# First full version of the two-layer trunk: Winograd-form split-fp32 projections, differential attention and bidirectional retention, with hand-ordered engines and shared SBUF slots

A Trainium2 kernel in Tile, reviewed for correctness before it was run.

## The reference

~~~python
import math
import jax, jax.numpy as jnp
from jax import lax
import numpy as np
D_MODEL = 1024
BATCH = 1
SEQ = 512
DEPTH = 2
DEC_BATCH = 1
DEC_SEQ = 512
PAST_LEN = 128
N_MIXERS = 2
EXPAND = 2
D_INNER = EXPAND * D_MODEL
N_HEADS = 8
DA_HEAD_DIM = D_INNER // (2 * N_HEADS)
DA_V_DIM = 2 * DA_HEAD_DIM
DA_QK_WIDTH = 2 * N_HEADS * DA_HEAD_DIM
DA_IN = 2 * DA_QK_WIDTH + 2 * D_INNER
ROPE_THETA = 10000.0
Q_BLOCK = 128
RET_QK_DIM = D_MODEL // N_HEADS
RET_V_DIM = D_INNER // N_HEADS
RET_QK_WIDTH = N_HEADS * RET_QK_DIM
RET_IN = 2 * RET_QK_WIDTH + 2 * D_INNER
RET_CHUNK = 128
RET_ROT_BASE = 10000.0
N_ATTN_LAYERS = (DEPTH + 1) // 2
N_RET_LAYERS = DEPTH // 2
NORM_EPS = 1e-6
SUBLN_EPS = 1e-5
kernel_name = "diffattn_retnet_bidir_encoder"
def rms_norm(x, g, eps):
    xf = x.astype(jnp.float32)
    y = xf * lax.rsqrt(jnp.mean(xf * xf, axis=-1, keepdims=True) + eps)
    return (y * g.astype(jnp.float32)).astype(x.dtype)
def rotary_half(x):
    S, d = x.shape[1], x.shape[-1]
    inv = ROPE_THETA ** (-jnp.arange(0, d, 2, dtype=jnp.float32) / d)
    ang = jnp.arange(S, dtype=jnp.float32)[:, None] * inv[None, :]
    cos = jnp.cos(ang)[None, :, None, :].astype(x.dtype)
    sin = jnp.sin(ang)[None, :, None, :].astype(x.dtype)
    x1, x2 = x[..., : d // 2], x[..., d // 2:]
    return jnp.concatenate([x1 * cos - x2 * sin, x2 * cos + x1 * sin], axis=-1)
def retention_rotate(x):
    S, d = x.shape[1], x.shape[-1]
    angle = 1.0 / (RET_ROT_BASE ** jnp.linspace(0.0, 1.0, d // 2, dtype=jnp.float32))
    ang = jnp.arange(S, dtype=jnp.float32)[:, None] * angle[None, :]
    cos = jnp.cos(ang)[None, :, None, :].astype(x.dtype)
    sin = jnp.sin(ang)[None, :, None, :].astype(x.dtype)
    xp = x.reshape(*x.shape[:-1], d // 2, 2)
    x0, x1 = xp[..., 0], xp[..., 1]
    return jnp.stack([x0 * cos - x1 * sin, x1 * cos + x0 * sin], axis=-1).reshape(x.shape)
def diff_attention(h, w_in, lq1, lk1, lq2, lk2, subln_g, w_out, lambda_init):
    B, S, _ = h.shape
    proj = h @ w_in
    q, k, v, gate = jnp.split(proj, [DA_QK_WIDTH, 2 * DA_QK_WIDTH, 2 * DA_QK_WIDTH + D_INNER], axis=-1)
    q = rotary_half(q.reshape(B, S, 2 * N_HEADS, DA_HEAD_DIM)) * (DA_HEAD_DIM ** -0.5)
    k = rotary_half(k.reshape(B, S, 2 * N_HEADS, DA_HEAD_DIM))
    v = v.reshape(B, S, N_HEADS, DA_V_DIM)
    f32 = jnp.float32
    lam = (jnp.exp(jnp.sum(lq1.astype(f32) * lk1.astype(f32)))
           - jnp.exp(jnp.sum(lq2.astype(f32) * lk2.astype(f32))) + lambda_init)
    n_blk = S // Q_BLOCK
    q_blocks = q.reshape(B, n_blk, Q_BLOCK, 2 * N_HEADS, DA_HEAD_DIM).transpose(1, 0, 2, 3, 4)
    def block(qi):
        s = jnp.einsum('bqhd,bkhd->bhqk', qi, k).astype(f32)
        p = jax.nn.softmax(s, axis=-1).reshape(B, N_HEADS, 2, Q_BLOCK, S)
        a = (p[:, :, 0] - lam * p[:, :, 1]).astype(v.dtype)
        return jnp.einsum('bhqk,bkhe->bqhe', a, v)
    o = lax.map(block, q_blocks)
    o = o.transpose(1, 0, 2, 3, 4).reshape(B, S, N_HEADS, DA_V_DIM)
    o = rms_norm(o, subln_g, SUBLN_EPS) * (1.0 - lambda_init)
    o = o.reshape(B, S, D_INNER) * jax.nn.silu(gate)
    return o @ w_out
def retention_direction(q, k, v, log_g, include_diag):
    B, S, H, dk = q.shape
    dv = v.shape[-1]
    C = RET_CHUNK
    n_chunk = S // C
    dt = q.dtype
    idx = jnp.arange(C, dtype=jnp.float32)
    diff = idx[:, None] - idx[None, :]
    mask = (diff >= 0) if include_diag else (diff > 0)
    intra = jnp.where(mask[None], jnp.exp(jnp.where(mask, diff, 0.0)[None] * log_g[:, None, None]), 0.0).astype(dt)
    q_decay = jnp.exp((idx + 1.0)[:, None] * log_g[None, :]).astype(dt)
    k_decay = jnp.exp((C - 1.0 - idx)[:, None] * log_g[None, :]).astype(dt)
    chunk_decay = jnp.exp(C * log_g).astype(dt)
    def to_chunks(t):
        return t.reshape(B, n_chunk, C, H, t.shape[-1]).transpose(1, 0, 2, 3, 4)
    def step(state, inp):
        qc, kc, vc = inp
        scores = jnp.einsum('bqhd,bkhd->bhqk', qc, kc) * intra[None]
        o = (jnp.einsum('bhqk,bkhe->bqhe', scores, vc)
             + jnp.einsum('bqhd,bhde->bqhe', qc * q_decay[None, :, :, None], state))
        state = (state * chunk_decay[None, :, None, None]
                 + jnp.einsum('bkhd,bkhe->bhde', kc * k_decay[None, :, :, None], vc))
        return state, o
    state0 = jnp.zeros((B, H, dk, dv), dt)
    _, o = lax.scan(step, state0, (to_chunks(q), to_chunks(k), to_chunks(v)))
    return o.transpose(1, 0, 2, 3, 4).reshape(B, S, H, dv)
def bidir_retention(h, w_in, decay_fwd, decay_bwd, subln_g, w_out):
    B, S, _ = h.shape
    proj = h @ w_in
    q, k, v, gate = jnp.split(proj, [RET_QK_WIDTH, 2 * RET_QK_WIDTH, 2 * RET_QK_WIDTH + D_INNER], axis=-1)
    q = retention_rotate(q.reshape(B, S, N_HEADS, RET_QK_DIM))
    k = retention_rotate(k.reshape(B, S, N_HEADS, RET_QK_DIM)) * (RET_QK_DIM ** -0.5)
    v = v.reshape(B, S, N_HEADS, RET_V_DIM)
    log_g_f = -jnp.exp(decay_fwd.astype(jnp.float32))
    log_g_b = -jnp.exp(decay_bwd.astype(jnp.float32))
    o_f = retention_direction(q, k, v, log_g_f, True)
    o_b = jnp.flip(retention_direction(jnp.flip(q, 1), jnp.flip(k, 1), jnp.flip(v, 1), log_g_b, False), 1)
    o = rms_norm(o_f + o_b, subln_g, SUBLN_EPS)
    o = o.reshape(B, S, D_INNER) * jax.nn.silu(gate)
    return o @ w_out
def trunk(x, norm_g, da_w_in, da_lambda_q1, da_lambda_k1, da_lambda_q2, da_lambda_k2,
          da_subln_g, da_w_out, ret_w_in, ret_decay_fwd, ret_decay_bwd, ret_subln_g,
          ret_w_out, final_norm_g):
    for i in range(DEPTH):
        h = rms_norm(x, norm_g[i], NORM_EPS)
        j = i // N_MIXERS
        if i % N_MIXERS == 0:
            lambda_init = 0.8 - 0.6 * math.exp(-0.3 * i)
            x = x + diff_attention(h, da_w_in[j], da_lambda_q1[j], da_lambda_k1[j], da_lambda_q2[j],
                                   da_lambda_k2[j], da_subln_g[j], da_w_out[j], lambda_init)
        else:
            x = x + bidir_retention(h, ret_w_in[j], ret_decay_fwd[j], ret_decay_bwd[j],
                                    ret_subln_g[j], ret_w_out[j])
    return rms_norm(x, final_norm_g, NORM_EPS)
def setup_inputs(seed: int = 0) -> dict:
    key = jax.random.key(seed)
    ks = jax.random.split(key, 16)
    f32 = jnp.float32
    base_decay = jnp.log(-jnp.log1p(-(2.0 ** (-5.0 - jnp.arange(N_HEADS, dtype=f32)))))
    return {
        "x_prompt": jax.random.normal(ks[0], (BATCH, SEQ, D_MODEL), f32),
        "x_sample": jax.random.normal(ks[1], (DEC_BATCH, DEC_SEQ, D_MODEL), f32),
        "norm_g": 1.0 + 0.02 * jax.random.normal(ks[2], (DEPTH, D_MODEL), f32),
        "da_w_in": jax.random.normal(ks[3], (N_ATTN_LAYERS, D_MODEL, DA_IN), f32) * D_MODEL ** -0.5,
        "da_lambda_q1": 0.1 * jax.random.normal(ks[4], (N_ATTN_LAYERS, DA_HEAD_DIM), f32),
        "da_lambda_k1": 0.1 * jax.random.normal(ks[5], (N_ATTN_LAYERS, DA_HEAD_DIM), f32),
        "da_lambda_q2": 0.1 * jax.random.normal(ks[6], (N_ATTN_LAYERS, DA_HEAD_DIM), f32),
        "da_lambda_k2": 0.1 * jax.random.normal(ks[7], (N_ATTN_LAYERS, DA_HEAD_DIM), f32),
        "da_subln_g": 1.0 + 0.02 * jax.random.normal(ks[8], (N_ATTN_LAYERS, DA_V_DIM), f32),
        "da_w_out": jax.random.normal(ks[9], (N_ATTN_LAYERS, D_INNER, D_MODEL), f32) * D_INNER ** -0.5,
        "ret_w_in": jax.random.normal(ks[10], (N_RET_LAYERS, D_MODEL, RET_IN), f32) * D_MODEL ** -0.5,
        "ret_decay_fwd": base_decay[None] + 0.1 * jax.random.normal(ks[11], (N_RET_LAYERS, N_HEADS), f32),
        "ret_decay_bwd": base_decay[None] + 0.1 * jax.random.normal(ks[12], (N_RET_LAYERS, N_HEADS), f32),
        "ret_subln_g": 1.0 + 0.02 * jax.random.normal(ks[13], (N_RET_LAYERS, RET_V_DIM), f32),
        "ret_w_out": jax.random.normal(ks[14], (N_RET_LAYERS, D_INNER, D_MODEL), f32) * D_INNER ** -0.5,
        "final_norm_g": 1.0 + 0.02 * jax.random.normal(ks[15], (D_MODEL,), f32),
    }
def reference(x_prompt, x_sample, norm_g, da_w_in, da_lambda_q1, da_lambda_k1, da_lambda_q2,
              da_lambda_k2, da_subln_g, da_w_out, ret_w_in, ret_decay_fwd, ret_decay_bwd,
              ret_subln_g, ret_w_out, final_norm_g):
    y_prompt = trunk(x_prompt, norm_g, da_w_in, da_lambda_q1, da_lambda_k1, da_lambda_q2, da_lambda_k2,
                     da_subln_g, da_w_out, ret_w_in, ret_decay_fwd, ret_decay_bwd, ret_subln_g,
                     ret_w_out, final_norm_g)
    y_sample = trunk(x_sample, norm_g, da_w_in, da_lambda_q1, da_lambda_k1, da_lambda_q2, da_lambda_k2,
                     da_subln_g, da_w_out, ret_w_in, ret_decay_fwd, ret_decay_bwd, ret_subln_g,
                     ret_w_out, final_norm_g)
    return (y_prompt, y_sample)
_drawn_inputs = setup_inputs
def setup_inputs(seed=0):
    import zlib
    import numpy as np
    out = dict(_drawn_inputs(seed))
    spreads = {}
    factors = {'da_lambda_q1': 6.61, 'da_subln_g': 5.263, 'ret_subln_g': 5.626, 'final_norm_g': 2.862}
    for name, (base, spread) in spreads.items():
        noise = np.random.default_rng([zlib.crc32(name.encode()), seed]).standard_normal(out[name].shape)
        drawn = base * np.exp(spread * noise) if base else spread * noise
        out[name] = __import__('jax').numpy.asarray(drawn.astype(out[name].dtype))
    for name, factor in factors.items():
        out[name] = (out[name] * factor).astype(out[name].dtype)
    return out
~~~

## The kernel

A first version; none has passed the check yet.

The kernel runs both sequences through one differential-attention layer and one retention layer. Each input projection is a seven-product Winograd scheme over 2x2 blocks, and each of its fp32 operands is split into a high and a low float32r part that go through three matmul passes. Attention and retention are software pipelines with PE, DVE and ACT in hand-written order. The output projection of each head is fed in as small "fill" steps between the stages of the next tiles. Twenty-eight single-buffered 4 KiB slots are reused from phase to phase so that everything fits in SBUF.

~~~python
import itertools
import math
from contextlib import ExitStack
import concourse.bass as bass
import concourse.tile as tile
from concourse import mybir
from concourse._compat import with_exitstack
F32 = mybir.dt.float32
F32R = mybir.dt.float32r
AF = mybir.ActivationFunctionType
ALU = mybir.AluOpType
AX = mybir.AxisListType
P = 128
S = 512
D = 1024
KT = D // P
NT = S // P
NH = 8
NG = 2
DI = 2048
SC = P ** -0.5
EPS = 1e-6
SUB_EPS = 1e-5
LAMBDA_INIT = 0.8 - 0.6 * math.exp(-0.3 * 0)
MAN = [mybir.EngineType.PE, mybir.EngineType.DVE, mybir.EngineType.Activation]
PASSES = ((0, 0), (0, 1), (1, 0))
WS_BUFS = 7
B_OF = dict(P1="B11", P2="B21", P5="T1", P6="T2", P3="B22", P7="T3", P4="T4")
B_SLOT = dict(B11=0, B21=4, T1=8, T2=12, B22=16, T3=20, T4=24)
BANK_OF = dict(P1="x", P6="x", P7="x", P4="x", P5="z", P3="z", P2="y")
OPENS = ("P1", "P5", "P2")
@with_exitstack
def trunk_kernel(
    ctx: ExitStack,
    tc: tile.TileContext,
    x_prompt, x_sample, norm_g, da_w_in, lq1, lk1, lq2, lk2, da_subln_g, da_w_out,
    ret_w_in, decay_fwd, decay_bwd, ret_subln_g, ret_w_out, final_norm_g,
    rope_tab, rot_tab, ident_in, dist_in,
    y_prompt, y_sample,
):
    nc = tc.nc
    xs = (x_prompt, x_sample)
    ys = (y_prompt, y_sample)
    cp = ctx.enter_context(tc.tile_pool(name="cp", bufs=1))
    wk = ctx.enter_context(tc.tile_pool(name="wk", bufs=2))
    pj = ctx.enter_context(tc.tile_pool(name="pj", bufs=3, space=bass.MemoryType.PSUM))
    sc = ctx.enter_context(tc.tile_pool(name="sc", bufs=1, space=bass.MemoryType.PSUM))
    dr = ctx.enter_context(tc.tile_pool(name="dr", bufs=1, space=bass.MemoryType.DRAM))
    cnt = [0]
    def nm(s):
        cnt[0] += 1
        return f"{s}_{cnt[0]}"
    def slot(i, shape, dt=F32, name="b"):
        return cp.tile(shape, dt, tag=f"b{i}", name=nm(name))
    def ws_t(shape):
        return wk.tile(shape, F32R, tag="ws", name=nm("ws"), bufs=WS_BUFS)
    def raw_t(shape):
        return wk.tile(shape, F32, tag="raw", name=nm("raw"), bufs=4)
    def st_t(shape, name="st"):
        return wk.tile(shape, F32, tag="st", name=nm(name), bufs=3)
    def c_t(name="c"):
        return wk.tile([P, S], F32, tag="c", name=nm(name), bufs=4)
    def e_t(name="e"):
        return wk.tile([P, S], F32, tag="e", name=nm(name), bufs=6)
    def m_t(name="m"):
        return wk.tile([P, S], F32, tag="m", name=nm(name), bufs=4)
    def os_t(dt=F32R, name="os"):
        return wk.tile([P, 2, S], dt, tag="os", name=nm(name), bufs=3)
    BUFS = dict(pj=3, sc=2, o=2, tp=1)
    def bank(tag, name=None):
        pool = pj if tag == "pj" else sc
        return pool.tile([P, S], F32, tag=tag, name=nm(name or tag), bufs=BUFS[tag])
    def col(n=1, tag="col", bufs=2):
        return wk.tile([P, n], F32, tag=tag, name=nm(tag), bufs=bufs)
    def dram(shape, name):
        return dr.tile(shape, F32, tag=name, name=name)
    def run(gen):
        for _ in gen:
            pass
    def step(gen, n=1):
        for _ in range(n):
            next(gen, None)
    ident = cp.tile([P, P], F32, tag="ident", name="ident")
    nc.sync.dma_start(ident, ident_in)
    ones = cp.tile([P, P], F32, tag="ones", name="ones")
    nc.vector.memset(ones, 1.0)
    mhalf = cp.tile([P, NT], F32, tag="mhalf", name="mhalf")
    nc.vector.memset(mhalf, -0.5)
    rows = cp.tile([P, P], F32, tag="rows", name="rows")
    nc.scalar.dma_start(rows[0:16, :], norm_g.rearrange("l (k p) -> (l k) p", p=P))
    nc.scalar.dma_start(rows[16:18, :], da_subln_g.rearrange("l (k p) -> (l k) p", p=P))
    nc.scalar.dma_start(rows[18:20, :], ret_subln_g.rearrange("l (k p) -> (l k) p", p=P))
    nc.scalar.dma_start(rows[20:28, :], final_norm_g.rearrange("(k p) -> k p", p=P))
    gcol = cp.tile([P, 28], F32, tag="gcol", name="gcol")
    def gains():
        gps = bank("tp", "gps")
        nc.tensor.transpose(gps[:, 0:28], rows[0:28, :], ident[0:28, 0:28])
        nc.vector.tensor_copy(gcol[:, 0:16], gps[:, 0:16])
        nc.vector.tensor_scalar(gcol[:, 16:18], gps[:, 16:18], 8.0 * (1.0 - LAMBDA_INIT), None, op0=ALU.mult)
        nc.vector.tensor_scalar(gcol[:, 18:20], gps[:, 18:20], 8.0, None, op0=ALU.mult)
        nc.vector.tensor_copy(gcol[:, 20:28], gps[:, 20:28])
    def gain(layer, k):
        return gcol[:, layer * KT + k:layer * KT + k + 1]
    def load_tab(tab):
        c = cp.tile([P, S], F32, tag="cos", name=nm("cos"))
        s = cp.tile([P, S], F32, tag="sin", name=nm("sin"))
        nc.sync.dma_start(c, tab[0])
        nc.sync.dma_start(s, tab[1])
        return c, s
    def hi_of(dst, src):
        nc.scalar.copy(dst, src)
    def lo_of(dst, src, hi, eng=None):
        (eng or nc.vector).tensor_tensor(dst, src, hi.bitcast(F32), op=ALU.subtract)
    Bop = {}
    def make_b(layer, source):
        def split(name, k, src, pool):
            t = slot(B_SLOT[name] + k, [P, 2, S], F32R, name)
            hi_of(t[:, 0, :], src)
            lo_of(t[:, 1, :], src, t[:, 0, :], nc.gpsimd if pool else nc.vector)
            Bop[name, k] = t
        def sub(out, a, b, pool=False):
            (nc.gpsimd if pool else nc.vector).tensor_tensor(out, a, b, op=ALU.subtract)
        two = [os_t(F32, "h") for _ in range(3)]
        h11 = [two[k // 2][:, k % 2, :] for k in range(4)]
        h12 = [two[2][:, 0, :], two[2][:, 1, :], e_t("h"), e_t("h")]
        h21 = [m_t("h") for _ in range(4)]
        for k in range(4):
            source(0, k, h11[k])
            split("B11", k, h11[k], k % 2)
            yield
        for k in range(4):
            source(0, 4 + k, h21[k])
            split("B21", k, h21[k], k % 2)
            yield
        for k in range(4):
            source(1, k, h12[k])
            sub(h11[k], h12[k], h11[k])
            split("T1", k, h11[k], k % 2)
            yield
        for k in range(4):
            h22 = e_t("h")
            source(1, 4 + k, h22)
            sub(h11[k], h22, h11[k])
            split("T2", k, h11[k], k % 2)
            split("B22", k, h22, 1 - k % 2)
            sub(h12[k], h22, h12[k])
            yield
        for k in range(4):
            split("T3", k, h12[k], k % 2)
            yield
        for k in range(4):
            sub(h21[k], h21[k], h11[k])
            split("T4", k, h21[k], k % 2)
            yield
    class Unit:
        def __init__(self, w, c0, kind, done, view=None):
            self.w, self.c0, self.kind, self.done = w, c0, kind, done
            self.view = view or (lambda r, i: r[:, :, i * P:(i + 1) * P])
            self.wide = kind == "wide"
            self.n_ws = 2 if self.wide else 1
            self.ops, self.x, self.s = {}, {}, {}
            self.banks = {}
        def load(self):
            def one(khalf, c0):
                r = raw_t([P, 4, 256])
                nc.sync.dma_start(r, self.w[khalf * S:(khalf + 1) * S, c0:c0 + 256].rearrange("(k p) c -> p k c", p=P))
                return r
            if self.wide:
                for i, k in ((0, 0), (0, 1), (1, 0), (1, 1)):
                    self.x[i, k] = one(k, self.c0 + 256 * i)
            else:
                for k in range(2):
                    r = one(k, self.c0)
                    for i in range(2):
                        self.x[i, k] = self.view(r, i)
        def like(self, t):
            if self.wide or len(self.x[0, 0].shape) == 3:
                return t
            return t.rearrange("p k (j i) -> p k j i", j=2)
        def prep(self, op):
            if not self.x:
                self.load()
            x = self.x
            n = 256 if self.wide else P
            def combine(a, b, fn):
                t = self.like(st_t([P, 4, n]))
                nc.vector.tensor_tensor(t, a, b, op=fn)
                return t
            if op == "P1":
                src = x[0, 0]
            elif op == "P2":
                src = x[0, 1]
            elif op == "P4":
                src = x[1, 1]
            elif op == "P5":
                src = self.s[1] = combine(x[1, 0], x[1, 1], ALU.add)
            elif op == "P6":
                src = self.s[2] = combine(self.s[1], x[0, 0], ALU.subtract)
            elif op == "P3":
                src = combine(x[0, 1], self.s[2], ALU.subtract)
            else:
                src = combine(x[0, 0], x[1, 0], ALU.subtract)
            if self.wide:
                hi, lo = ws_t([P, 4, n]), ws_t([P, 4, n])
            else:
                s = ws_t([P, 2, 4, n])
                hi, lo = s[:, 0], s[:, 1]
            hi_of(self.like(hi), src)
            lo_of(self.like(lo), src, self.like(hi), nc.gpsimd if op in ("P2", "P6", "P7") else nc.vector)
            self.ops[op] = (hi, lo)
        def product(self, op):
            which = BANK_OF[op]
            n_banks = 2 if self.wide else 1
            if op in OPENS:
                self.banks[which] = [bank(dict(x="pj", z="sc", y="o")[which], which) for _ in range(n_banks)]
            a, b = self.ops.pop(op), B_OF[op]
            last = op in ("P4", "P3", "P2")
            if not self.wide:
                ps = self.banks[which][0]
                for k in range(4):
                    for i, (u, v) in enumerate(PASSES):
                        nc.tensor.matmul(
                            ps, a[u][:, k, :], Bop[b, k][:, v, :], start=(op in OPENS and k == 0 and i == 0),
                            stop=(k == 3 and i == 2), skip_group_check=True)
                return
            for t in range(NT):
                ps = self.banks[which][t // 2][:, (t % 2) * 256:(t % 2) * 256 + 256]
                for k in range(4):
                    for i, (u, v) in enumerate(PASSES):
                        nc.tensor.matmul(
                            ps, Bop[b, k][:, v, t * P:(t + 1) * P], a[u][:, k, :],
                            start=(op in OPENS and t % 2 == 0 and k == 0 and i == 0),
                            stop=(k == 3 and i == 2), skip_group_check=True)
        def evac(self, op, bulk):
            n = 2 if self.wide else 1
            X, Z, Y = (self.banks.get(q) for q in "xzy")
            s = self.s
            if op == "P1":
                s["c1"] = [c_t() for _ in range(n)]
                for u in range(n):
                    nc.scalar.copy(s["c1"][u], X[u])
            elif op == "P2":
                s["e11"] = [e_t() for _ in range(n)]
                for u in range(n):
                    nc.vector.tensor_tensor(s["e11"][u], Y[u], s["c1"][u], op=ALU.add)
            elif op == "P5":
                s["c5"] = [c_t() for _ in range(n)]
                for u in range(n):
                    nc.scalar.copy(s["c5"][u], Z[u])
            elif op == "P6":
                s["c2"] = [c_t() for _ in range(n)]
                for u in range(n):
                    nc.scalar.copy(s["c2"][u], X[u])
            elif op == "P3":
                s["e12"] = [e_t() for _ in range(n)]
                for u in range(n):
                    nc.vector.tensor_tensor(s["e12"][u], Z[u], s["c2"][u], op=ALU.add)
                self.done(bulk, 0, 1, [(t, u) for u, t in enumerate(s["e12"])], s)
            elif op == "P7":
                s["e22"] = [e_t() for _ in range(n)]
                for u in range(n):
                    nc.vector.tensor_tensor(s["e22"][u], X[u], s["c5"][u], op=ALU.add)
                self.done(bulk, 1, 1, [(t, u) for u, t in enumerate(s["e22"])], s)
            else:
                self.done(bulk, 0, 0, [(t, u) for u, t in enumerate(s["e11"])], s)
                self.done(bulk, 1, 0, [(t, u) for u, t in enumerate(X)], s)
    def rot_done(dst, tab, scaled):
        cos, sin = tab
        def mul(out, a, t):
            if scaled:
                nc.vector.scalar_tensor_tensor(out, a, SC, t, op0=ALU.mult, op1=ALU.mult)
            else:
                nc.vector.tensor_tensor(out, a, t, op=ALU.mult)
        def store(g, i, r):
            o = os_t()
            def parts():
                hi_of(o[:, 0, :], r)
                lo_of(o[:, 1, :], r, o[:, 0, :], nc.gpsimd)
                for j in range(2):
                    nc.sync.dma_start(dst[g][j, i * 64:(i + 1) * 64], o[j * 64:(j + 1) * 64].bitcast(F32))
            return parts
        def done(bulk, i, g, tiles, s):
            if i == 0:
                s["b0", g] = tiles[0][0]
                return
            a, b = s["b0", g], tiles[0][0]
            m1, m2, m3 = m_t(), m_t(), m_t()
            def second():
                mul(m2, b, sin)
                mul(m3, b, cos)
            def first():
                mul(m1, a, cos)
                nc.gpsimd.tensor_tensor(m1, m1, m2, op=ALU.subtract)
            def other():
                mul(m2, a, sin)
                nc.gpsimd.tensor_tensor(m3, m3, m2, op=ALU.add)
            if g == 0:
                second()
            else:
                bulk.append(second)
            bulk.append(first)
            bulk.append(other)
            bulk.append(lambda: store(g, 0, m1)())
            bulk.append(lambda: store(g, 1, m3)())
        return done
    def gate_done(dst, gc):
        def done(bulk, i, g, tiles, s):
            x = tiles[0][0]
            th = m_t("th")
            direct = i == 1 and g == 0
            out = th if direct else x
            def act():
                nc.scalar.activation(th, x, AF.Tanh, scale=0.5)
                nc.vector.scalar_tensor_tensor(out, th, 1.0, x, op0=ALU.add, op1=ALU.mult)
            def put():
                nc.scalar.activation(out, out, AF.Copy, scale=gcol[:, gc + i:gc + i + 1])
                nc.sync.dma_start(dst[g][:, i, :], out)
            if direct:
                act()
            else:
                bulk.append(act)
            bulk.append(put)
        return done
    def v_done(dst):
        def done(bulk, i, g, tiles, s):
            for x, u in tiles:
                def put(x=x, u=u):
                    o = os_t()
                    hi_of(o[:, 0, :], x)
                    lo_of(o[:, 1, :], x, o[:, 0, :])
                    nc.sync.dma_start(
                        dst[i, g][:, :, u * S:(u + 1) * S].rearrange("a p c -> p a c"), o.bitcast(F32))
                if i == 1 and g == 0:
                    put()
                else:
                    bulk.append(put)
        return done
    SEQ = ("P1", "P2", "P5", "P6", "P3", "P7", "P4")
    def product_order(units, together):
        out = [(u, op) for op in SEQ[:-1] for u in units[:together]]
        tail = [(u, "P4") for u in units[:together]]
        rest = units[together:]
        for u in rest:
            out.append((u, "P1"))
            out += tail
            out += [(u, op) for op in SEQ[1:-1]]
            tail = [(u, "P4")]
        return out + tail
    def projections(units, together):
        order = product_order(units, together)
        bulk = []
        ready = 0
        left = 0
        for n, (u, op) in enumerate(order):
            while ready < len(order):
                v, p = order[ready]
                held = sum(w.n_ws for w, _ in order[n:ready])
                if held + v.n_ws > WS_BUFS:
                    break
                v.prep(p)
                ready += 1
                if n and ready > n + 1 and sum(w.n_ws for w, _ in order[n:ready]) >= WS_BUFS:
                    break
            u.product(op)
            u.evac(op, bulk)
            for _ in range(4 if len(bulk) < 12 else 6):
                if bulk:
                    bulk.pop(0)()
            yield
        while bulk:
            bulk.pop(0)()
        yield
    def norm_stats(o, scale_col=None):
        ss = col(tag="css")
        if scale_col is None:
            nc.scalar.activation(o[:, 256:512], o[:, 0:256], AF.Square, accum_out=ss)
        else:
            nc.scalar.activation(o[:, 256:512], o[:, 0:256], AF.Square, scale=scale_col, accum_out=ss)
        nc.gpsimd.tensor_scalar(ss, ss, 256 * SUB_EPS, None, op0=ALU.add)
        rs = col(tag="crs")
        nc.gpsimd.tensor_tensor(rs, ss, mhalf[:, 0:1], op=ALU.pow)
        if scale_col is None:
            return rs
        rr = col(tag="crr")
        nc.gpsimd.tensor_tensor(rr, rs, scale_col, op=ALU.mult)
        return rr
    def norm_apply(o, rr):
        on = wk.tile([P, 256], F32, tag="on", name=nm("on"), bufs=2)
        nc.scalar.activation(on, o[:, 0:256], AF.Copy, scale=rr)
        return on
    def turn_o(o, on):
        for e in range(2):
            nc.tensor.transpose(o[:, 256 + e * P:256 + (e + 1) * P], on[:, e * P:(e + 1) * P], ident)
    def gate_o(o, sg, oT, t):
        og = wk.tile([P, 2, P], F32, tag="og", name=nm("og"), bufs=2)
        tok = slice(t * P, (t + 1) * P)
        nc.vector.tensor_tensor(og, o[:, 256:512].rearrange("p (e c) -> p e c", e=2), sg[:, :, tok], op=ALU.mult)
        hi_of(oT[0][:, :, tok], og)
        lo_of(oT[1][:, :, tok], og, oT[0][:, :, tok], nc.gpsimd)
    xT = {}
    def new_xT():
        for g in range(NG):
            for u in range(KT // 2):
                t = slot(20 + 4 * g + u, [P, 2, S], F32, "xT")
                for i in range(2):
                    xT[g, 2 * u + i] = t[:, i, :]
                xT["pair", g, u] = t
    def out_weights(w, h, q):
        r = raw_t([P, 2, 256])
        nc.sync.dma_start(r, w[h * 256:(h + 1) * 256, q * 256:(q + 1) * 256].rearrange("(e p) c -> p e c", p=P))
        s = ws_t([P, 2, 2, 256])
        hi_of(s[:, 0], r)
        lo_of(s[:, 1], r, s[:, 0], nc.gpsimd)
        return s
    def out_steps(w, h, oT, after=None):
        ws = []
        for g in range(NG):
            for dm in range(KT):
                q, m = divmod(dm, 2)
                if len(ws) <= q:
                    ws.append(out_weights(w, h, q))
                ps = bank("pj")
                n = 0
                for e in range(2):
                    for a, b in PASSES:
                        nc.tensor.matmul(ps, ws[q][:, a, e, m * P:(m + 1) * P], oT[g][b][:, e, :],
                                         start=(n == 0), stop=(n == 5))
                        n += 1
                nc.vector.tensor_tensor(xT[g, dm], ps, xT[g, dm], op=ALU.add)
                if after:
                    after(g, dm)
                yield
    def new_oT(g):
        return [slot(16 + 2 * g + a, [P, 2, S], F32R, "oT") for a in range(2)]
    def load_qk(src, i):
        t = slot(i, [P, 2, S], F32R, "qk")
        nc.sync.dma_start(t.bitcast(F32), src)
        return t
    def load_v(src, i):
        out = []
        for a in range(2):
            t = slot(i + a, [P, NT, 256], F32R, "v")
            nc.sync.dma_start(t.bitcast(F32), src[a].rearrange("p (t e) -> p t e", t=NT))
            out.append(t)
        return out
    def load_sg(src):
        t = os_t(F32, "sg")
        nc.sync.dma_start(t, src)
        return t
    class Rms:
        def __init__(self):
            self.acc, self.col = {}, {}
        def take(self, g, dm):
            sq = c_t("sq")
            nc.scalar.activation(sq, xT[g, dm], AF.Square)
            if dm == 0:
                self.first = sq
            elif dm == 1:
                self.acc[g] = m_t("acc")
                nc.gpsimd.tensor_tensor(self.acc[g], self.first, sq, op=ALU.add)
            elif dm < KT - 1:
                nc.gpsimd.tensor_tensor(self.acc[g], self.acc[g], sq, op=ALU.add)
            else:
                ssp = bank("pj", "ssp")
                for i, q in enumerate((self.acc[g], sq)):
                    for t in range(NT):
                        nc.tensor.matmul(ssp[:, 2 * t:2 * t + 2], q[:, t * P:(t + 1) * P], ones[:, 0:2],
                                         start=(i == 0 and t == 0), stop=(i == 1), skip_group_check=True)
                m = col(NT, "ms")
                nc.vector.tensor_scalar(
                    m, ssp[:, 0:2 * NT].rearrange("p (t two) -> p t two", two=2)[:, :, 0],
                    1.0 / D, EPS, op0=ALU.mult, op1=ALU.add)
                r = col(NT, "rstd")
                nc.gpsimd.tensor_tensor(r, m, mhalf, op=ALU.pow)
                self.col[g] = r
        def row(self, g):
            dg = m_t("dg")
            for t in range(NT):
                nc.vector.tensor_scalar(dg[:, t * P:(t + 1) * P], ident, self.col[g][:, t:t + 1], None, op0=ALU.mult)
            R = bank("sc", "R")
            nc.tensor.matmul(R, ones, dg, start=True, stop=True)
            Rs = e_t("R")
            nc.scalar.copy(Rs, R)
            return Rs
    qk_d = {}
    v_d = {}
    g_d = {}
    for layer in range(2):
        for h in range(NH):
            for g in range(NG):
                v_d[layer, h, g] = dram([2, P, NT * 256], f"v{layer}{h}{g}")
                g_d[layer, h, g] = dram([P, 2, S], f"g{layer}{h}{g}")
                for which in range(2):
                    if layer == 0 or h % 2 == 0:
                        qk_d[layer, which, h, g] = dram([2, P, 2, S], f"qk{layer}{which}{h}{g}")
    x_d = {(g, u): dram([P, 2, S], f"x{g}{u}") for g in range(NG) for u in range(KT // 2)}
    w1, wo1, w2, wo2 = da_w_in[0], da_w_out[0], ret_w_in[0], ret_w_out[0]
    tab = load_tab(rope_tab)
    def half_view(r, i):
        return r.rearrange("p k (j two i) -> p k j two i", j=2, two=2)[:, :, :, i, :]
    def parity_view(r, i):
        return r.rearrange("p k (j i two) -> p k j i two", j=2, two=2)[:, :, :, :, i]
    def units1():
        out = []
        for h in range(NH):
            q, k = (Unit(w1, which * DI + h * 256, "pair",
                         rot_done({g: qk_d[0, which, h, g] for g in range(NG)}, tab, which == 0), half_view)
                    for which in range(2))
            gt = Unit(w1, 3 * DI + h * 256, "pair", gate_done({g: g_d[0, h, g] for g in range(NG)}, 16))
            out += [q, gt, k] if h % 2 else [q, k, gt]
            if h % 2 == 0:
                out.append(Unit(w1, 2 * DI + h * 256, "wide",
                                v_done({(i, g): v_d[0, h + i, g] for i in range(2) for g in range(NG)})))
        return out
    def units2(tab2):
        out = []
        for h in range(0, NH, 2):
            q, k = (Unit(w2, which * D + h * P, "pair",
                         rot_done({g: qk_d[1, which, h, g] for g in range(NG)}, tab2, which == 1), parity_view)
                    for which in range(2))
            gts = [Unit(w2, 2 * D + DI + (h + i) * 256, "pair", gate_done({g: g_d[1, h + i, g] for g in range(NG)}, 18))
                   for i in range(2)]
            v = Unit(w2, 2 * D + h * 256, "wide",
                     v_done({(i, g): v_d[1, h + i, g] for i in range(2) for g in range(NG)}))
            out += [q, gts[0], k, v, gts[1]]
        return out
    xnat = {}
    for g in range(NG):
        for t in range(NT):
            xnat[g, t] = slot(20 + 4 * g + t, [P, D], F32, "xnat")
            nc.sync.dma_start(xnat[g, t], xs[g][0, t * P:(t + 1) * P, :])
        if g == 0:
            first_units = units1()
            for u in first_units[:2]:
                u.load()
    TURN = itertools.cycle(["tp", "o", "sc", "o", "sc"])
    def x_norm(g, t):
        ss = col(1, "ssf", 4)
        jk = slot(12 + t, [P, D], F32, "jk")
        nc.scalar.activation(jk, xnat[g, t], AF.Square, accum_out=ss)
        nc.gpsimd.tensor_scalar(ss, ss, 1.0 / D, EPS, op0=ALU.mult, op1=ALU.add)
        r = col(1, "rsf", 4)
        nc.gpsimd.tensor_tensor(r, ss, mhalf[:, 0:1], op=ALU.pow)
        nc.vector.tensor_scalar(xnat[g, t], xnat[g, t], r, None, op0=ALU.mult)
    def x_source(g, k, out):
        ps = bank(next(TURN), "xtp")
        for t in range(NT):
            nc.tensor.transpose(ps[:, t * P:(t + 1) * P], xnat[g, t][:, k * P:(k + 1) * P], ident)
        if k % 2:
            nc.scalar.activation(out, ps, AF.Copy, scale=gain(0, k))
        else:
            nc.vector.tensor_scalar(out, ps, gain(0, k), None, op0=ALU.mult)
    with tc.manual_schedule(engines=set(MAN)):
        gains()
        for t in range(NT):
            x_norm(0, t)
        made = make_b(0, x_source)
        step(made, 8)
        for t in range(NT):
            x_norm(1, t)
        step(made, 4)
        proj = projections(first_units, 2)
        step(proj, 4)
        run(made)
        run(proj)
    lv = os_t(F32, "lv")
    lvv = lv.rearrange("p a s -> p (a s)")[:, 0:4 * P].rearrange("p (a s) -> p a s", a=4)
    for i, l in enumerate((lq1, lk1, lq2, lk2)):
        nc.sync.dma_start(lvv[:, i, :], l[0:1, :].partition_broadcast(P))
    dec = cp.tile([P, 2, NH], F32, tag="dec", name="dec")
    nc.sync.dma_start(dec[:, 0, :], decay_fwd[0:1, :].partition_broadcast(P))
    nc.sync.dma_start(dec[:, 1, :], decay_bwd[0:1, :].partition_broadcast(P))
    lp = wk.tile([P, 2, P], F32, tag="on", name="lp", bufs=2)
    nc.vector.tensor_tensor(lp[:, 0, :], lvv[:, 0, :], lvv[:, 1, :], op=ALU.mult)
    nc.vector.tensor_tensor(lp[:, 1, :], lvv[:, 2, :], lvv[:, 3, :], op=ALU.mult)
    ls = cp.tile([P, 2], F32, tag="ls", name="ls")
    nc.vector.tensor_reduce(ls, lp, op=ALU.add, axis=AX.X)
    nc.scalar.activation(ls, ls, AF.Exp)
    neglam = cp.tile([P, 1], F32, tag="neglam", name="neglam")
    nc.vector.tensor_tensor(neglam, ls[:, 1:2], ls[:, 0:1], op=ALU.subtract)
    nc.vector.tensor_scalar(neglam, neglam, -LAMBDA_INIT, None, op0=ALU.add)
    lr = cp.tile([P, 2, NH], F32, tag="lr", name="lr")
    nc.scalar.activation(lr, dec, AF.Exp)
    nc.vector.tensor_scalar(lr[:, 0, :], lr[:, 0, :], -1.0, None, op0=ALU.mult)
    tiles = [(h, g, t) for h in range(NH) for g in range(NG) for t in range(NT)]
    N = len(tiles)
    qk, vt, sg, oT = {}, {}, {}, {}
    st = [{} for _ in tiles]
    def fetch1(h, g):
        for j in range(2):
            for which in range(2):
                qk[h, g, j, which] = load_qk(qk_d[0, which, h, g][j], 4 * g + 2 * j + which)
        vt[h, g] = load_v(v_d[0, h, g], 8 + 2 * g)
        sg[h, g] = load_sg(g_d[0, h, g])
    def scores(i):
        h, g, t = tiles[i]
        st[i]['s'] = []
        for j in range(2):
            s = bank("sc")
            for n, (a, b) in enumerate(PASSES):
                nc.tensor.matmul(s, qk[h, g, j, 0][:, a, t * P:(t + 1) * P], qk[h, g, j, 1][:, b, :],
                                 start=(n == 0), stop=(n == 2))
            st[i]['s'].append(s)
    def row_max(i):
        st[i]['nm'] = []
        for s in st[i]['s']:
            m = col(tag="nm", bufs=4)
            nc.vector.tensor_reduce(m, s, op=ALU.max, axis=AX.X, negate=True)
            st[i]['nm'].append(m)
    def exps(i):
        p = slot(12 + i % 2, [P, 2, S], F32, "p")
        sm = col(2, "sm")
        for j in range(2):
            nc.scalar.activation(p[:, j, :], st[i]['s'][j], AF.Exp, bias=st[i]['nm'][j], accum_out=sm[:, j:j + 1])
        st[i].update(p=p, sm=sm)
    def combine(i):
        p, sm = st[i]['p'], st[i]['sm']
        rc = col(2, "rc", 4)
        nc.vector.reciprocal(rc, sm)
        cc = col(tag="cc")
        nc.vector.tensor_scalar(cc, sm[:, 0:1], rc[:, 1:2], neglam, op0=ALU.mult, op1=ALU.mult)
        nc.vector.scalar_tensor_tensor(p[:, 0, :], p[:, 1, :], cc, p[:, 0, :], op0=ALU.mult, op1=ALU.add)
        st[i]['rc'] = rc
    def transp(i):
        p = st[i]['p']
        tp = bank("tp", "tpa")
        for j in range(NT):
            nc.tensor.transpose(tp[:, j * P:(j + 1) * P], p[:, 0, j * P:(j + 1) * P], ident)
        st[i]['tp'] = tp
    def a_hi(i):
        aT = slot(14 + i % 2, [P, 2, S], F32R, "aT")
        hi_of(aT[:, 0, :], st[i]['tp'])
        st[i]['aT'] = aT
    def a_lo(i):
        aT = st[i]['aT']
        lo_of(aT[:, 1, :], st[i]['tp'], aT[:, 0, :])
    def av(i):
        h, g, t = tiles[i]
        aT = st[i]['aT']
        o = bank("o")
        n = 0
        for a, b in PASSES:
            for j in range(NT):
                nc.tensor.matmul(o[:, 0:256], aT[:, a, j * P:(j + 1) * P], vt[h, g][b][:, j, :],
                                 start=(n == 0), stop=(n == 11))
                n += 1
        st[i]['o'] = o
    def gated(i):
        h, g, t = tiles[i]
        if t == 0:
            oT[h, g] = new_oT(g)
        gate_o(st[i]['o'], sg[h, g], oT[h, g], t)
    def first_xT():
        for g in range(NG):
            for k in range(KT):
                r = raw_t([P, NT, P])
                nc.sync.dma_start(r, xs[g][0, :, k * P:(k + 1) * P].rearrange("(t p) c -> p t c", p=P))
                ps = bank("pj", "xtp")
                for t in range(NT):
                    nc.tensor.transpose(ps[:, t * P:(t + 1) * P], r[:, t, :], ident)
                nc.scalar.copy(xT[g, k], ps)
                yield
    def at(f, i):
        if 0 <= i < N:
            f(i)
    rms = Rms()
    fetch1(0, 0)
    fetch1(0, 1)
    new_xT()
    with tc.manual_schedule(engines=set(MAN)):
        fills = [first_xT()]
        def fill(n):
            for _ in range(n):
                while fills and next(fills[0], StopIteration) is StopIteration:
                    fills.pop(0)
        for i in range(N + 3):
            at(scores, i)
            at(combine, i - 1)
            at(row_max, i)
            at(transp, i - 1)
            at(a_hi, i - 1)
            if 0 <= i - 2 < N:
                st[i - 2]['on'] = norm_apply(st[i - 2]['o'], st[i - 2]['rr'])
            at(exps, i)
            at(gated, i - 3)
            at(a_lo, i - 1)
            fill(1)
            at(av, i - 1)
            if 0 <= i - 1 < N:
                st[i - 1]['rr'] = norm_stats(st[i - 1]['o'], st[i - 1]['rc'][:, 0:1])
            if 0 <= i - 2 < N:
                turn_o(st[i - 2]['o'], st[i - 2]['on'])
            fill(1)
            if 3 <= i < N + 3 and (i - 3) % 8 == 3:
                h = tiles[i - 3][0]
                oT[h, 1] = new_oT(1)
                fills.append(out_steps(wo1, h, [oT[h, g] for g in range(NG)], rms.take if h == NH - 1 else None))
            if i < N and i % 4 == 1 and i > 4:
                nh, ng = tiles[i][0:2]
                if ng == 1 and nh + 1 < NH:
                    fetch1(nh + 1, 0)
                elif ng == 0 and nh > 0:
                    fetch1(nh, 1)
        for f in fills:
            run(f)
    tab2 = load_tab(rot_tab)
    with tc.manual_schedule(engines=set(MAN)):
        R = {g: rms.row(g) for g in range(NG)}
        for g in range(NG):
            for u in range(KT // 2):
                nc.sync.dma_start(x_d[g, u], xT["pair", g, u])
        def h_source(g, k, out):
            nc.vector.scalar_tensor_tensor(out, xT[g, k], gain(1, k), R[g], op0=ALU.mult, op1=ALU.mult)
        made = make_b(1, h_source)
        second_units = units2(tab2)
        for u in second_units[:2]:
            u.load()
        step(made, 12)
        proj = projections(second_units, 2)
        step(proj, 4)
        run(made)
        run(proj)
    blocks = [(h, g) for h in range(NH) for g in range(NG)]
    NB = len(blocks)
    qk, vt, sg, oT = {}, {}, {}, {}
    Fs, aTs, os_, ons, rr = {}, {}, {}, {}, {}
    def fetch2(b):
        h, g = blocks[b]
        for which in range(2):
            qk[b, which] = load_qk(qk_d[1, which, h - h % 2, g][h % 2], 2 * (b % 2) + which)
        vt[b] = load_v(v_d[1, h, g], 4 + 2 * (b % 2))
        sg[b] = load_sg(g_d[1, h, g])
    def decay(h):
        Fd = st_t([P, 896], "F")
        nc.sync.dma_start(Fd, dist_in)
        mid = wk.tile([P, P], F32, tag="og", name=nm("mid"), bufs=2)
        mid2 = wk.tile([P, P], F32, tag="og", name=nm("mid2"), bufs=2)
        nc.vector.tensor_scalar(mid, Fd[:, 384:512], 0.0, lr[:, 0, h:h + 1], op0=ALU.max, op1=ALU.mult)
        nc.vector.tensor_scalar(mid2, Fd[:, 384:512], 0.0, lr[:, 1, h:h + 1], op0=ALU.min, op1=ALU.mult)
        nc.vector.tensor_tensor(mid, mid, mid2, op=ALU.add)
        nc.scalar.activation(Fd[:, 0:384], Fd[:, 0:384], AF.Exp, scale=lr[:, 1, h:h + 1])
        nc.scalar.activation(Fd[:, 512:896], Fd[:, 512:896], AF.Exp, scale=lr[:, 0, h:h + 1])
        nc.scalar.activation(Fd[:, 384:512], mid, AF.Exp)
        Fs[h] = Fd
    def score2(b, j):
        h, g = blocks[b]
        s = bank("sc", "s2")
        for i, (u, v) in enumerate(PASSES):
            nc.tensor.matmul(s, qk[b, 1][:, u, j * P:(j + 1) * P], qk[b, 0][:, v, :], start=(i == 0), stop=(i == 2))
        t1 = m_t("rt")
        nc.vector.tensor_tensor(t1, s, Fs[h][:, 384 - P * j:896 - P * j], op=ALU.mult)
        aT = slot(8 + 4 * (b % 2) + j, [P, 2, S], F32R, "aTr")
        hi_of(aT[:, 0, :], t1)
        lo_of(aT[:, 1, :], t1, aT[:, 0, :])
        aTs[b, j] = aT
    def av2(b, t):
        o = os_[b, t] = bank("o")
        n = 0
        for u, v in PASSES:
            for j in range(NT):
                nc.tensor.matmul(o[:, 0:256], aTs[b, j][:, u, t * P:(t + 1) * P], vt[b][v][:, j, :],
                                 start=(n == 0), stop=(n == 11))
                n += 1
    rms = Rms()
    fetch2(0)
    fetch2(1)
    decay(0)
    new_xT()
    for g in range(NG):
        for u in range(KT // 2):
            nc.sync.dma_start(xT["pair", g, u], x_d[g, u])
    tiles2 = [(b, t) for b in range(NB) for t in range(NT)]
    N2 = len(tiles2)
    with tc.manual_schedule(engines=set(MAN)):
        fills = []
        for j in range(NT):
            score2(0, j)
        for i in range(N2 + 2):
            if i < N2:
                b, t = tiles2[i]
                if b + 1 < NB:
                    if t == 0 and blocks[b + 1][1] == 0:
                        decay(blocks[b + 1][0])
                    score2(b + 1, t)
                av2(b, t)
                rr[i] = norm_stats(os_[b, t])
                fill(1)
                if t == 3 and b + 2 < NB:
                    fetch2(b + 2)
            if 0 <= i - 1 < N2:
                b1, t1 = tiles2[i - 1]
                ons[i - 1] = norm_apply(os_[b1, t1], rr[i - 1])
                turn_o(os_[b1, t1], ons[i - 1])
                h, g = blocks[b1]
                if t1 == 0:
                    oT[h, g] = new_oT(g)
                gate_o(os_[b1, t1], sg[b1], oT[h, g], t1)
                if t1 == 3 and g == 1:
                    fills.append(out_steps(wo2, h, [oT[h, gg] for gg in range(NG)],
                                           rms.take if h == NH - 1 else None))
            fill(1)
        for f in fills:
            run(f)
        n = 0
        for g in range(NG):
            for k in range(KT):
                fin = gcol[:, 20 + k:21 + k]
                if k % 2:
                    nc.scalar.activation(xT[g, k], xT[g, k], AF.Copy, scale=fin)
                else:
                    nc.vector.tensor_scalar(xT[g, k], xT[g, k], fin, None, op0=ALU.mult)
            for t in range(NT):
                y = slot(4 * g + t, [P, D], F32, "y")
                for i in range(2):
                    ps = bank(("sc", "o")[n % 2], "yps")
                    for k in range(4):
                        nc.tensor.transpose(ps[:, k * P:(k + 1) * P], xT[g, 4 * i + k][:, t * P:(t + 1) * P], ident)
                    yi = y[:, i * S:(i + 1) * S]
                    rcol = rms.col[g][:, t:t + 1]
                    if n % 2:
                        nc.vector.tensor_scalar(yi, ps, rcol, None, op0=ALU.mult)
                    else:
                        nc.scalar.activation(yi, ps, AF.Copy, scale=rcol)
                    nc.sync.dma_start(ys[g][0, t * P:(t + 1) * P, i * S:(i + 1) * S], yi)
                    n += 1
_INS = ['x_prompt', 'x_sample', 'norm_g', 'da_w_in', 'da_lambda_q1', 'da_lambda_k1', 'da_lambda_q2',
        'da_lambda_k2', 'da_subln_g', 'da_w_out', 'ret_w_in', 'ret_decay_fwd', 'ret_decay_bwd',
        'ret_subln_g', 'ret_w_out', 'final_norm_g']
_OUTS = [((1, S, D), 'float32'), ((1, S, D), 'float32')]
def _tables():
    import numpy as np
    pos = np.arange(S, dtype=np.float32)[:, None]
    def tab(inv):
        ang = (pos * inv[None, :].astype(np.float32)).astype(np.float32).astype(np.float64)
        c = np.cos(ang).astype(np.float32).T
        s = np.sin(ang).astype(np.float32).T
        return np.ascontiguousarray(np.stack([np.concatenate([c, c]), np.concatenate([s, s])]))
    half = P // 2
    inv1 = (10000.0 ** (-np.arange(0, P, 2, dtype=np.float64) / P)).astype(np.float32)
    lin = (np.arange(half, dtype=np.float32) / np.float32(half - 1)).astype(np.float64)
    inv2 = np.float32(1.0) / (10000.0 ** lin).astype(np.float32)
    dist = np.arange(896, dtype=np.float32)[None, :] - 384.0 - np.arange(P, dtype=np.float32)[:, None]
    return [("rope", tab(inv1)), ("rot", tab(inv2)), ("ident", np.eye(P, dtype=np.float32)),
            ("dist", np.ascontiguousarray(dist.astype(np.float32)))]
def kernel(**inputs):
    import numpy as _np
    import concourse.bacc as _bacc
    import concourse.tile as _tile
    from concourse import mybir as _mybir
    from concourse.bass_utils import run_bass_kernel_spmd as _run
    nc = _bacc.Bacc("TRN2", target_bir_lowering=False, num_devices=1, dynamic_dma_scratch_size=1024)
    arrays, args = {}, []
    named = [(n, _np.ascontiguousarray(_np.asarray(inputs[n]))) for n in _INS] + _tables()
    for name, a in named:
        arrays[f"in_{name}_dram"] = a
        args.append(nc.dram_tensor(f"in_{name}_dram", a.shape, _mybir.dt.from_np(a.dtype), kind="ExternalInput").ap())
    for i, (shape, dtype) in enumerate(_OUTS):
        dt = _mybir.dt.from_np(_np.dtype(dtype))
        args.append(nc.dram_tensor(f"out_{i}_dram", shape, dt, kind="ExternalOutput").ap())
    with _tile.TileContext(nc) as tc:
        trunk_kernel(tc, *args)
    r = _run(nc, [arrays], core_ids=[0])
    got = tuple(r.results[0][f"out_{i}_dram"] for i in range(len(_OUTS)))
    return got
~~~

## The check

The check is the build for the chip, then a run in the instruction-level simulator with its race detector on. The run must end, and the outputs must be finite and agree with the reference within bounds. The ways it can end:

A. it passes
B. a data race: two accesses to the same memory (SBUF, PSUM or DRAM) that nothing orders, a PSUM bank conflict among them
C. a semaphore race: a wait that different increments can meet, or an increment or clear that is not ordered with a wait and can change what the wait sees
D. deadlock or hang: instructions wait on each other for ever, whether the build finds the cycle, the simulator stops, or the run times out
E. NaN or inf turns up in an output or on the way
F. wrong values: finite, but they differ from the reference by more than the check allows
G. a read of memory that was never written or still holds another tile's data, or an access out of bounds
H. the build refuses the kernel: no space, an operand or instruction that the hardware rules do not allow, or a check of the builder such as low-precision accumulation
I. the chip stops the program with an error

## The review, before the run

**Order of risk.** PE, DVE and ACT keep program order inside `manual_schedule`. The `slot()` tags have one buffer each. A new tile therefore needs every access to its predecessor to be reachable without passing its own first write.

**oT in attention (least trusted).** `new_oT(g)` always uses slots `16 + 2 * g + a`, for every head.
- Each trip makes two fill calls. `first_xT` yields 16 times and uses trips 0–7, so `out_steps` for head 0 starts at trip 8. Its step s runs at trip 8 + s//2.
- Steps 6 and 7 (g=0, dm=6 and 7) fall in trip 11. They read `oT[0,0]` in slots 16/17.
- `at(gated, i - 3)` in trip 11 is tile 8 = (head 1, g 0, t 0). It creates `oT[1,0]` in the same slots, and ACT writes it through `hi_of(oT[0][:, :, tok], og)`. This stands before both fills of the trip.
- Step 6 has q=3, m=0, so `ws.append(out_weights(w, h, q))` emits an ACT `hi_of(s[:, 0], r)` behind that write.
- The cycle: ACT's write of `oT[1,0]` waits for the release of `oT[0,0]`. The release waits for PE steps 6 and 7. Step 6 waits for ACT's weight split, which is queued behind the blocked write.

Starting the fills one trip earlier would have avoided this overlap.

**oT in retention.** The same fault is worse here. `out_steps` is appended at `t1 == 3 and g == 1`, trip 8h+8. At trip 8h+9, `gate_o` writes the next head's `oT[.,0]` while steps 2–7 of the old head are still to come. Those steps need more ACT weight splits.

**oT[h,1] is made twice.** The loop does `oT[h, 1] = new_oT(1)` and passes that tile to `out_steps`. One trip later `gated` runs `if t == 0: oT[h, g] = new_oT(g)` and fills a different tile. The g=1 matmuls name a tile that nothing writes. If the builder checks this while tracing, it comes before the scheduling failure. Otherwise PE is already stuck at step 6, ahead of step 8.

**Checked and found safe**
- Winograd algebra: T4 is B21−T2, so X = P1+P6+P7+P4 is C21. C11, C12 and C22 also come out right.
- PSUM: pj 3 + sc 2 + o 2 + tp 1 = 8 banks. A wide unit holds two pj banks and its neighbour one. The final X is read at once in every `done`.
- Start flags: wide units set `start` only for `t % 2 == 0`. The second half then finds cleared bits and overwrites, as the Trainium skill's "PSUM — Partial Sum Buffer" page describes.
- Projection slots: ws is capped at 7, c peaks at 4 and st at 3. In layer 2, e peaks at 6 (R[1], two h12, two e11, one h22). The four m tiles of h21 die before `rot_done` needs any.
- Attention slots: p and aT alternate, and `gated(i-3)` frees an o bank before `av(i-1)`. sg peaks at 3 os tiles.
- SBUF: about 224,000 bytes against 228,352, if the 1,024-byte DMA scratch is honoured.
- No GpSimd operation takes a PSUM operand, and no DVE operation takes two.
- Numerics: 1/sqrt(256(mean+eps)) and the doubled silu give the factor 8. The sign of `neglam`, the decay slices and the include-diagonal rule are right. The q/k permutation cancels in the dot product.
- Doubtful but not decisive: F32 DMA into float32r tiles through `bitcast`, GpSimd `pow`, and the shape `partition_broadcast` gives on a [1, N] row.

Slot allocation happens in the build, so the ACT/PE cycle should stop the kernel before any simulation.

A 3%, B 2%, C 1%, D 63%, E 2%, F 4%, G 16%, H 8%, I 1%
Forecast: D.

## The result

The version deadlocked.

~~~text
DeadlockException: Deadlock detected!
Tile v_1317_7290 (needed by I-7291, InstDMACopy from kernel.py::443) is waiting for a slot of tag 'b8' of pool 'cp' (bufs=1); all of that tag's slots are held by v_1141_6652.
Tile v_1318_7292 (needed by I-7293, InstDMACopy from kernel.py::443) is waiting for a slot of tag 'b9' of pool 'cp' (bufs=1); all of that tag's slots are held by v_1142_6654.
Tile qk_1400_7602 (needed by I-7603, InstDMACopy from kernel.py::437) is waiting for a slot of tag 'b4' of pool 'cp' (bufs=1); all of that tag's slots are held by qk_1228_6964.
Tile qk_1401_7604 (needed by I-7605, InstDMACopy from kernel.py::437) is waiting for a slot of tag 'b5' of pool 'cp' (bufs=1); all of that tag's slots are held by qk_1229_6966.
Tile qk_1402_7606 (needed by I-7607, InstDMACopy from kernel.py::437) is waiting for a slot of tag 'b6' of pool 'cp' (bufs=1); all of that tag's slots are held by qk_1230_6968.
Tile qk_1403_7608 (needed by I-7609, InstDMACopy from kernel.py::437) is waiting for a slot of tag 'b7' of pool 'cp' (bufs=1); all of that tag's slots are held by qk_1231_6970.
Tile v_1404_7610 (needed by I-7611, InstDMACopy from kernel.py::443) is waiting for a slot of tag 'b10' of pool 'cp' (bufs=1); all of that tag's slots are held by v_1232_6972.
Tile v_1405_7612 (needed by I-7613, InstDMACopy from kernel.py::443) is waiting for a slot of tag 'b11' of pool 'cp' (bufs=1); all of that tag's slots are held by v_1233_6974.
Tile sg_1406_7614 (needed by I-7615, InstDMACopy from kernel.py::448) is waiting for a slot of tag 'os' of pool 'wk' (bufs=3); all of that tag's slots are held by sg_1143_6656, sg_1234_6976, sg_1319_7294.
Tile raw_1441_7731 (needed by I-7732, InstDMACopy from kernel.py::410) is waiting for a slot of tag 'raw' of pool 'wk' (bufs=4); all of that tag's slots are held by raw_1269_7093, raw_1372_7481, raw_1392_7559, raw_1419_7651.
Tile oT_1266_7086 (needed by I-7090, InstTensorCopy from kernel.py::111) is waiting for a slot of tag 'b16' of pool 'cp' (bufs=1); all of that tag's slots are held by oT_1086_6453.
Tile qk_1485_7920 (needed by I-7921, InstDMACopy from kernel.py::437) is waiting for a slot of tag 'b0' of pool 'cp' (bufs=1); all of that tag's slots are held by qk_1313_7282.
Tile qk_1486_7922 (needed by I-7923, InstDMACopy from kernel.py::437) is waiting for a slot of tag 'b1' of pool 'cp' (bufs=1); all of that tag's slots are held 
  line 860, in kernel: with _tile.TileContext(nc) as tc:
~~~

## The repair

A later version passed the same check. Against the failing version:

~~~diff
--- before.py
+++ after.py
@@ -423,7 +423,7 @@
                 n = 0
                 for e in range(2):
                     for a, b in PASSES:
-                        nc.tensor.matmul(ps, ws[q][:, a, e, m * P:(m + 1) * P], oT[g][b][:, e, :],
+                        nc.tensor.matmul(ps, ws[q][:, a, e, m * P:(m + 1) * P], oT[h, g][b][:, e, :],
                                          start=(n == 0), stop=(n == 5))
                         n += 1
                 nc.vector.tensor_tensor(xT[g, dm], ps, xT[g, dm], op=ALU.add)
@@ -684,7 +684,7 @@
             at(exps, i)
             at(gated, i - 3)
             at(a_lo, i - 1)
-            fill(1)
+            fill(1 if i > 5 else 2)
             at(av, i - 1)
             if 0 <= i - 1 < N:
                 st[i - 1]['rr'] = norm_stats(st[i - 1]['o'], st[i - 1]['rc'][:, 0:1])
@@ -693,8 +693,7 @@
             fill(1)
             if 3 <= i < N + 3 and (i - 3) % 8 == 3:
                 h = tiles[i - 3][0]
-                oT[h, 1] = new_oT(1)
-                fills.append(out_steps(wo1, h, [oT[h, g] for g in range(NG)], rms.take if h == NH - 1 else None))
+                fills.append(out_steps(wo1, h, oT, rms.take if h == NH - 1 else None))
             if i < N and i % 4 == 1 and i > 4:
                 nh, ng = tiles[i][0:2]
                 if ng == 1 and nh + 1 < NH:
@@ -795,9 +794,8 @@
                 if t1 == 0:
                     oT[h, g] = new_oT(g)
                 gate_o(os_[b1, t1], sg[b1], oT[h, g], t1)
-                if t1 == 3 and g == 1:
-                    fills.append(out_steps(wo2, h, [oT[h, gg] for gg in range(NG)],
-                                           rms.take if h == NH - 1 else None))
+                if t1 == 3 and g == 0:
+                    fills.append(out_steps(wo2, h, oT, rms.take if h == NH - 1 else None))
             fill(1)
         for f in fills:
             run(f)
~~~

## Which parts matter

Each of these was run through the same check:

- only the part of the repair at lines 687 to 687 (from `fill(1)`) of the failing version: was refused by the build ("  line 860, in kernel: with _tile.TileContext(nc) as tc:")
- the repair without its part at lines 687 to 687 (from `fill(1)`) of the failing version: deadlocked, as before

## Why

**The fault.** Four places together cause it.
- `new_oT(g)` gives every head the same single-buffered slots, `16 + 2 * g + a`.
- In the attention loop, `at(gated, i - 3)` stands before both `fill(1)` calls.
- `fills = [first_xT()]` uses 16 fill steps, which is all of trips 0 to 7 at two per trip.
- `out_steps` emits each ACT weight split only when a step first needs it.

**The order of events.**
- Head 0's `out_steps` is queued in trip 6 but starts in trip 8. Its steps 0 to 5 fall in trips 8 to 10, and steps 6 and 7 in trip 11.
- Steps 0 to 7 read `oT[0,0]`. Trip 11 also runs `gated` for tile 8 (head 1, g 0, t 0), which makes `oT[1,0]` and writes it with `hi_of`, ahead of step 6.
- Step 6 has q=3 and m=0, so it calls `out_weights`, whose `hi_of(s[:, 0], r)` is queued on ACT behind that write.

**The message agrees, counting names.**
- From `oT[0,0]` in trip 3 to `oT[1,0]` in trip 11 there are 8 × 16 regular names. To these add 6 for `new_oT`, 20 for `first_xT`, 12 for steps 0 to 5 and 14 for two fetches.
- That makes 180, and 1266 − 1086 = 180. So `oT_1086` is `oT[0,0]` and `oT_1266` is `oT[1,0]`.
- After the two new `oT` names and one `og`, step 6's raw tile is `raw_1269`. The message lists it as still holding a slot. Line 111 is the `nc.scalar.copy` of `hi_of`.

**The cycle.** In code order the holder `oT_1086` is first written in trip 3, the waiter `oT_1266` is first written in trip 11, and the holder's last two reader steps come after that write. The waiter's ACT write waits for b16. b16 waits for PE steps 6 and 7. Step 6 waits for the split of `raw_1269`, which sits on ACT behind the blocked write.

The other listed waits that can be counted out (qk, v, sg, raw) are downstream. There the holder whose slot is due next (for sg, the oldest of the three listed) has its last use before the waiter in code, but the engines have stopped.

**The repair.**
- `fill(1 if i > 5 else 2)` gives trips 0 to 5 three steps each, so `first_xT` ends in trip 5. Head 0's steps start in trip 7, and steps 6 and 7 fall in trip 10, before the write in trip 11. Later heads keep this alignment.
- This cures the attention cycle. The repair without it deadlocked as before, so it is necessary.
- It is not sufficient, since on its own it was refused by the build.

**The other lines.**
- The failing loop makes `oT[h, 1]` at the append and captures it in a list. One trip later `gated` replaces it (`if t == 0`) and writes only the new tile. The g=1 matmuls therefore name a tile that nothing writes.
- Passing the dictionary and reading `oT[h, g][b]` when the step is emitted removes this.
- The retention change appends at `g == 0`, trip 8h+4 instead of 8h+8. By reading, the old order put steps 2 to 7 after the next head's `oT` write in trip 8h+9, which is the same cycle. The new order emits step 7 in trip 8h+8. The early append also needs the late lookup, because `oT[h, 1]` does not exist yet.

**Not settled.** The reason for the refusal of line 687 alone is not shown; the unwritten tile is the likely one. The retention cycle was never shown by a message. The remaining edits were not run one by one.

## On a chip

The build stops, so no program reaches a chip. The cycle is nevertheless real: ScalarE takes its queue strictly in order, and the Trainium skill's "Debugging Trainium Hangs" page lists an unsatisfiable set of waits as a cause of hangs, so the same order with hand-written waits would hang. This rests on the skill pages and the code; no chip run is shown.

## The review in hindsight

The forecast was right, and for the right cause. The deciding step was the trip count: "`first_xT` yields 16 times and uses trips 0–7, so `out_steps` for head 0 starts at trip 8", which put steps 6 and 7 in trip 11 beside the first write of `oT[1,0]`.

The review then closed the cycle with the part that is easy to miss. "Step 6 has q=3, m=0", so an ACT weight split stands behind the blocked ACT write. Without that split, steps 6 and 7 could have gone ahead on PE and freed the slot. The names `oT_1086`, `oT_1266` and `raw_1269` match this by count.

Its remark that "Starting the fills one trip earlier would have avoided this overlap" is what line 687 of the repair does. It also found the twice-made `oT[h, 1]` and the retention order, both of which the repair changes. It left open whether the unwritten tile or the scheduling failure would be reported first, and the run settled that.

The places it listed as safe were left unchanged by the version that passed. No real flaw stands out.

## What to carry to other kernels

When work is fed in small steps between the stages of a pipeline with fixed engine order, count the trip in which each step lands, including the steps used by whatever is queued ahead of it. For every single-buffered slot, check that the last reader of the old tile is emitted before the first write of the new one, and look for a helper instruction of that reader queued behind the write on the same engine. One deadlock can hide other faults: here the line that cured the cycle, run alone, was refused by the build.
